# A change to a kernel

A Trainium2 kernel in raw Bass. Each change is traced through the code before it is run; then its result is given, and at the end why.

## The inputs

From the reference program:

~~~python
D_MODEL = 2048
BATCH = 1
SEQ = 128
DEPTH = 2
DEC_BATCH = 1
DEC_SEQ = 256
PAST_LEN = 128
GRID_W = 64
N_MIXERS = 2
N_NA_LAYERS = (DEPTH + 1) // 2
N_DN_LAYERS = DEPTH // 2
EPS = 1e-6
Q_BLOCK = 128
NA_HEADS = 16
NA_HEAD_DIM = D_MODEL // NA_HEADS
NA_WIDTH = NA_HEADS * NA_HEAD_DIM
NA_IN = 4 * NA_WIDTH
WIN_R = 8
WIN_C = 16
DN_K_HEADS = 16
DN_V_HEADS = 32
DN_HEAD_DIM = 128
DN_KEY_WIDTH = DN_K_HEADS * DN_HEAD_DIM
DN_VAL_WIDTH = DN_V_HEADS * DN_HEAD_DIM
DN_CONV_WIDTH = 2 * DN_KEY_WIDTH + DN_VAL_WIDTH
DN_IN = DN_CONV_WIDTH + DN_VAL_WIDTH + 4 * DN_V_HEADS
DN_CONV = 5
DN_CHUNK = 64
kernel_name = "hybrid_natten_deltanet_diffusion_step"
_drawn_inputs = setup_inputs
def setup_inputs(seed: int = 0) -> dict:
    key = jax.random.key(seed)
    ks = jax.random.split(key, 24)
    f32 = jnp.float32
    def nrm(k, shape, s=1.0):
        return jax.random.normal(k, shape, f32) * s
    dt = jnp.exp(jax.random.uniform(ks[19], (N_DN_LAYERS, 2, DN_V_HEADS), f32,
                                    jnp.log(1e-3), jnp.log(1e-1)))
    return {
        "x_prompt": nrm(ks[0], (BATCH, SEQ, D_MODEL)),
        "x_sample": nrm(ks[1], (DEC_BATCH, DEC_SEQ, D_MODEL)),
        "cache_na_k": nrm(ks[2], (DEC_BATCH, N_NA_LAYERS, PAST_LEN, NA_HEADS, NA_HEAD_DIM)),
        "cache_na_v": nrm(ks[3], (DEC_BATCH, N_NA_LAYERS, PAST_LEN, NA_HEADS, NA_HEAD_DIM)),
        "state_dn": nrm(ks[4], (DEC_BATCH, N_DN_LAYERS, 2, DN_V_HEADS, DN_HEAD_DIM, DN_HEAD_DIM), 0.1),
        "c": nrm(ks[5], (DEC_BATCH, D_MODEL)),
        "c_ctx": nrm(ks[6], (D_MODEL,)),
        "norm_w": 1.0 + nrm(ks[7], (DEPTH, D_MODEL), 0.02),
        "ada_w": nrm(ks[8], (DEPTH, D_MODEL, 3 * D_MODEL), 0.5 * D_MODEL ** -0.5),
        "ada_b": nrm(ks[9], (DEPTH, 3 * D_MODEL), 0.02),
        "na_w_in": nrm(ks[10], (N_NA_LAYERS, D_MODEL, NA_IN), D_MODEL ** -0.5),
        "na_w_out": nrm(ks[11], (N_NA_LAYERS, NA_WIDTH, D_MODEL), NA_WIDTH ** -0.5),
        "na_rpb": nrm(ks[12], (N_NA_LAYERS, NA_HEADS, 2 * WIN_R - 1, 2 * WIN_C - 1), 0.1),
        "dn_w_in": nrm(ks[13], (N_DN_LAYERS, D_MODEL, DN_IN), D_MODEL ** -0.5),
        "dn_conv_w": nrm(ks[14], (N_DN_LAYERS, DN_CONV, DN_CONV_WIDTH), DN_CONV ** -0.5),
        "dn_a_log": jnp.log(jax.random.uniform(ks[15], (N_DN_LAYERS, 2, DN_V_HEADS), f32, 1.0, 16.0)),
        "dn_dt_bias": jnp.log(jnp.expm1(dt)),
        "dn_norm_w": 1.0 + nrm(ks[16], (N_DN_LAYERS, DN_HEAD_DIM), 0.02),
        "dn_w_out": nrm(ks[17], (N_DN_LAYERS, DN_VAL_WIDTH, D_MODEL), DN_VAL_WIDTH ** -0.5),
        "final_norm_w": 1.0 + nrm(ks[18], (D_MODEL,), 0.02),
    }
def setup_inputs(seed=0):
    import zlib
    import numpy as np
    out = dict(_drawn_inputs(seed))
    spreads = {}
    factors = {'cache_na_k': 3.45,
     'cache_na_v': 2.822,
     'na_rpb': 64.0,
     'dn_norm_w': 27.072,
     'final_norm_w': 7.833}
    for name, (base, spread) in spreads.items():
        noise = np.random.default_rng([zlib.crc32(name.encode()), seed]).standard_normal(out[name].shape)
        drawn = base * np.exp(spread * noise) if base else spread * noise
        out[name] = __import__('jax').numpy.asarray(drawn.astype(out[name].dtype))
    for name, factor in factors.items():
        out[name] = (out[name] * factor).astype(out[name].dtype)
    return out
~~~

## The kernel

This version passes the check below. Parts that the changes do not touch are left out, as marked.

~~~python
from contextlib import ExitStack
import concourse.bass as bass
import numpy as np
from concourse import mybir
F32 = mybir.dt.float32
F32R = mybir.dt.float32r
ACT = mybir.ActivationFunctionType
ALU = mybir.AluOpType
AX_X = mybir.AxisListType.X
P = 128
D_MODEL = 2048
KT = D_MODEL // P
CTX = 128
LAT = 256
T = CTX + LAT
CHUNKS = T // P
# ... lines 17 to 20 left out
DN_K_HEADS = 16
# ... lines 22 to 31 left out
CONV_OUT = PADDED - 2 * PAD
# ... lines 33 to 39 left out
CONSTS = ["ident", "ones", "le", "ge", "gt", "lt", "near", "grid"]
def shape_constants():
# ... lines 42 to 46 left out
    tables = {"ident": m == i, "ones": m >= 0, "le": m <= i, "ge": m >= i, "gt": m > i, "lt": m < i,
              "near": m // 16 == i // 16, "grid": grid}
# ... lines 49 to 82 left out
        plan += plan_fill([], [k]) + [("ada", k)]
    return plan
NA_PLAN = (with_ada([0, 1, 2, 3, 4]) + [("scores",)] + with_ada([5, 6]) + [("values",)] + plan_fill([], [7])
           + [("turn_probs",), ("ada", 7), ("attend",)])
NEWTON = 3
INVERT = [["ct"], ["p2", "p2t"], ["p4", "p4t", "x1"], ["p8t", "x2"], ["x3"], ["xt0"]]
for _n in range(1, NEWTON + 1):
    INVERT += [[f"t{_n}"], [f"xn{_n}", f"xt{_n}"]]
INVERT += [["res"], ["xf"]]
READ_BY_SCALAR = {"p2", "p2t", "p4", "p4t", "p8t", "xt0"} | {f"x{a}{n}" for a in "nt" for n in range(1, NEWTON + 1)}
_last = [("invert", n) for n in range(5, len(INVERT) - 1)] + [("recall", "A"), ("invert", len(INVERT) - 1)]
_scan = [("apply", "0"), ("apply", "A"), ("state", "A"), ("state", "0"), ("recall", "B"), ("apply", "B"), ("out",)]
DN_PLAN = (plan_fill([("decay", 0), ("decay", 1), ("broad", 1), ("decay", 2), ("broad", 2)], [0, 1])
           + plan_fill([], [2, 3, 4]) + [("norms",)] + plan_fill([], [5]) + [("gram",)]
# ... lines 97 to 102 stand in the diff
        what, arg = item[0], item[1] if len(item) > 1 else None
        if what == "decay":
            made.append((f"decay{arg}", "act"))
        elif what == "broad":
            made.append((f"broad{arg}", "act"))
        elif what == "norms":
            made += [("ss0", "act"), ("ss1", "act")]
        elif what == "gram":
            made += [(f"gram{c}", "dve") for c in range(CHUNKS)]
        elif what == "values":
            made.append((f"values{arg}", "dve"))
        elif what == "invert":
            for c in range(CHUNKS):
                made += [(f"{p}_{c}", "act" if p in READ_BY_SCALAR else "dve") for p in INVERT[arg]]
        elif what in ("recall", "apply"):
            made.append((f"{what}{arg}", "act" if what == "apply" and arg == "B" else "dve"))
        elif what == "state":
            made.append((f"state{arg}", "act" if arg == "0" else "dve"))
# ... lines 121 to 124 left out
PRODUCT_AT = {name: n for n, (name, _) in enumerate(PRODUCTS)}
RING, RING_AT = 4, 2
assert len(PRODUCTS) % RING == 0
SCAN = {"0": (0, 0), "A": (1, 2), "B": (2, 1)}
def emit(nc, known, dram):
    steps = Steps(known)
    done = steps.done
    with ExitStack() as ctx:
# ... lines 133 to 136 left out
        banks = [ctx.enter_context(nc.psum_tensor(f"bank{n}", [P, 512], F32)) for n in range(8)]
# ... lines 138 to 144 left out
        K = {n: consts[:, j, :] for j, n in enumerate(CONSTS)}
# ... lines 146 to 155 left out
        TAB = [P, CHUNKS, 2, DN_V_HEADS]
# ... lines 157 to 159 left out
        bg = sb("bg", [P, CHUNKS, P])
        beta_now = sb("beta_now", [P, CHUNKS, 2, 2])
        g_now = sb("g_now", [P, CHUNKS, 2, 2])
# ... lines 163 to 188 left out
        V = region.take("V", [P, CHUNKS, P])
        gate_na = region.take("gate_na", [P, T])
        cache_k1 = region.take("cache_k1", [P, P])
# ... lines 192 to 194 left out
        probsT = region.take("probsT", [P, CTX + CHUNKS * LAT])
# ... lines 196 to 199 left out
        for c in range(CHUNKS):
            for name in ("mtr", "d", "e", "f", "g", "x"):
                inv[name, c] = region.take(f"inv_{name}{c}", [P, 4, P], F32R)
        overlay = Region(f32r_at - scratch_at)
        vn = {s: overlay.take(f"v_new{s}", [P, 4, P]) for s in "0AB"}
        vs = {s: overlay.take(f"v_state{s}", [P, 4, P]) for s in "0A"}
# ... lines 206 to 213 left out
        for c in range(CHUNKS):
            for name in ("c", "mt"):
                inv[name, c] = region.take(f"inv_{name}{c}", [P, 4, P])
        R = {"A": inv["mt", 1], "B": inv["mt", 2]}
# ... lines 218 to 220 left out
        dn_v = region.take("dn_v", [P, CHUNKS, 2, P])
        k_nat = region.take("k_nat", [P, CHUNKS, P])
        gram = region.take("gram", [P, 2, 2, P])
        decay = [region.take(f"decay{c}", [P, 4, P]) for c in range(CHUNKS)]
        q_dec = [None] + [region.take(f"q_dec{c}", [P, 4, P]) for c in (1, 2)]
        S = region.take("S", [P, 4, P])
# ... lines 227 to 248 left out
        def raw_wait(eng, phase, turn, k):
            n, _, per, _, _, _ = pos[phase]
            eng.wait_ge(raw_full[(n + k) % RAW_SLOTS], 16 * ((n + k) // RAW_SLOTS + 1) + turn * (16 * per // RAW_SLOTS))
            return (n + k) % RAW_SLOTS
        def split_place(phase, turn, k):
            n, m, per, split, _, _ = pos[phase]
# ... lines 255 to 259 left out
        def split_hi(act, phase, turn, k):
            raw_n, mk = split_place(phase, turn, k)
            _, _, per, split, _, _ = pos[phase]
# ... lines 263 to 274 left out
        def multiply(pe, phase, turn, k, part, hi, lo):
            raw_n, mk = split_place(phase, turn, k)
            _, m, per, split, t, tiles = pos[phase]
            tile, half = k // 2, k % 2
            bank = banks[(t + tile) % 2]
# ... lines 280 to 284 left out
            for j in range(part * each, (part + 1) * each):
# ... lines 286 to 288 left out
                nc.tensor.matmul(bank[:, 0:T], w_hi[:, slot, w], hi[:, kt, :], start=kt == 0, stop=False)
                nc.tensor.matmul(bank[:, 0:T], w_hi[:, slot, w], lo[:, kt, :], start=False, stop=False)
                last = nc.tensor.matmul(bank[:, 0:T], w_lo[:, slot, w], hi[:, kt, :], start=False, stop=kt == KT - 1)
            if part == FILL - 1:
                last.then_inc(s["halves_done"], 1)
        def tile_done(eng, phase, turn, tile):
            _, m, _, split, t, _ = pos[phase]
            eng.wait_ge(s["halves_done"], m + 2 * tile + 2 + turn * split)
            return banks[(t + tile) % 2]
        def tile_read(eng, phase, turn, tile):
            _, _, _, _, t, tiles = pos[phase]
# ... lines 300 to 302 left out
        def half_used(eng, phase, turn, k):
            n, _, per, _, _, _ = pos[phase]
            eng.wait_ge(consumed[(n + k) % RAW_SLOTS], (n + k) // RAW_SLOTS + 2 + turn * (per // RAW_SLOTS))
        def barrier(eng, me, phase):
            names = [p for p, _ in PHASES]
# ... lines 308 to 313 left out
        def ring(name):
            return banks[RING_AT + PRODUCT_AT[name] % RING]
        def ring_free(name):
            n = PRODUCT_AT[name] - RING
            before, reader = PRODUCTS[n]
            return reader, "v_newB" if before == "applyB" else before, n < 0
        def wait_steps(eng, turn, *which):
            latest = {}
            for engine, name, *back in which:
                at = steps.count(engine, name) - (steps.per_turn(engine) if back and back[0] else 0)
                latest[engine] = max(at, latest.get(engine, 0))
            for engine, at in latest.items():
                eng.wait_ge(steps.sems[engine], at + turn * steps.per_turn(engine) if steps.known else CREDIT)
# ... lines 327 to 348 left out
        def _(sp):
# ... lines 350 to 359 left out
        def _(pe):
            pe.sem_inc(s["tensor_steps"], CREDIT)
            pe.sem_inc(ada_used, 2)
            def sum_squares(pe, phase, turn):
                for k in range(KT):
                    wait_steps(pe, turn, ("act", f"square{k}"))
                    mm = nc.tensor.matmul(banks[2][:, 0:T], K["ones"], squares[:, k % 2, :], start=k == 0,
# ... lines 367 to 371 left out
            def ada_half(bank, weights, k):
                tile, half = k // 2, k % 2
                for j in range(HALF_K):
                    kt = half * HALF_K + j
                    mm = nc.tensor.matmul(bank[:, 2 * tile:2 * tile + 2], weights[:, j * P:(j + 1) * P],
                                          cond[:, kt, :], start=kt == 0, stop=kt == KT - 1)
                return mm
            def ada(pe, phase, turn):
                for g in range(2):
                    wait_steps(pe, turn, ("dve", f"mods{g}", 1))
                    for k in range(8):
                        slot = raw_wait(pe, phase, turn, 8 * g + k)
                        ada_half(banks[4 + g], raw[:, slot, :], k).then_inc(consumed[slot], 1)
            def na(pe, phase, turn):
                for item in NA_PLAN:
                    if item[0] == "part":
                        multiply(pe, phase, turn, item[1], item[2], h_hi, h_lo)
                    elif item[0] == "scores":
                        tile_read(pe, phase, turn, 1)
                        wait_steps(pe, turn, ("dve", "probsT1", 1))
                        mm = nc.tensor.matmul(banks[2][:, 0:CTX], qk[:, 0, 0:CTX], qk[:, 1, 0:CTX], start=True, stop=True)
                        done("pe", "scores0", mm)
                        wait_steps(pe, turn, ("dve", "y", 1), ("pool", "cache_k1"))
                        for r in range(2):
                            q = qk[:, 0, CTX + r * P:CTX + (r + 1) * P]
                            nc.tensor.matmul(banks[3 + r][:, 0:LAT], q, qk[:, 1, CTX:T], start=True, stop=True)
                            mm = nc.tensor.matmul(banks[3 + r][:, LAT:T], q, cache_k1[:], start=True, stop=True)
                            done("pe", f"scores{r + 1}", mm)
                    elif item[0] == "values":
                        tile_read(pe, phase, turn, 2)
                        wait_steps(pe, turn, ("act", "V", 1))
                        for c in range(CHUNKS):
                            mm = nc.tensor.transpose(banks[5][:, c * P:(c + 1) * P], vT[:, c * P:(c + 1) * P], K["ident"])
                        done("pe", "values", mm)
                    elif item[0] == "turn_probs":
                        wait_steps(pe, turn, ("pool", "probs2"), ("dve", "probsT0", 1))
                        nc.tensor.transpose(banks[6][:, 0:P], probs[:, 0:P], K["ident"])
                        def turned(bank, at, c):
                            for r in range(2):
                                src = probs[:, CTX + r * T + c * P:CTX + r * T + (c + 1) * P]
                                mm = nc.tensor.transpose(bank[:, at + r * P:at + (r + 1) * P], src, K["ident"])
                            return mm
                        done("pe", "probsT0", turned(banks[6], P, 0))
                        turned(banks[2], 0, 1)
                        done("pe", "probsT1", turned(banks[2], LAT, 2))
                    elif item[0] == "attend":
                        wait_steps(pe, turn, ("dve", "probsT1"), ("act", "V"), ("pool", "cache_v1"))
# ... lines 419 to 434 left out
            def ba(pe, phase, turn):
# ... lines 436 to 439 left out
                for c in range(CHUNKS):
                    mm = nc.tensor.transpose(banks[2][:, c * P:(c + 1) * P], bgT[:, c * P:(c + 1) * P], K["ident"])
                done("pe", "bg", mm)
                wait_steps(pe, turn, ("dve", "bg"))
                for n, masks in enumerate((("le", "ge"), ("gt", "lt"), ("ones", "ones"))):
                    for c in range(CHUNKS):
                        for d in range(2):
                            at = (c * 2 + d) * DN_V_HEADS
                            mm = nc.tensor.matmul(banks[3 + n][:, at:at + DN_V_HEADS], K[masks[d]],
                                                  bg[:, c, 64 + 32 * d:96 + 32 * d], start=True, stop=True)
                    done("pe", f"sums{n}", mm)
            def dn(pe, phase, turn):
                o_bank = [banks[6], banks[7]]
                for item in DN_PLAN:
# ... lines 454 to 456 left out
                    elif what == "decay":
                        wait_steps(pe, turn, ("pool", f"g_mask{arg}"), ring_free(f"decay{arg}"))
                        for d, mask in enumerate(("gt", "lt")):
                            mm = nc.tensor.matmul(ring(f"decay{arg}")[:, 2 * d * P:(2 * d + 2) * P], K[mask],
# ... lines 461 to 463 left out
                    elif what == "broad":
                        wait_steps(pe, turn, ring_free(f"broad{arg}"))
                        mm = nc.tensor.matmul(ring(f"broad{arg}")[:], K["ones"],
                                              g_mask[:].rearrange("p v i -> p (v i)"), start=True, stop=True)
                        done("pe", f"broad{arg}", mm)
                    elif what == "norms":
                        for n in range(2):
                            wait_steps(pe, turn, ("pool", f"square{n}"), ring_free(f"ss{n}"))
                            mm = nc.tensor.matmul(ring(f"ss{n}")[:, 0:T], K["ones"], qk_sq[:, n, :], start=True, stop=True)
                            done("pe", f"ss{n}", mm)
                    elif what == "gram":
                        for c in range(CHUNKS):
                            wait_steps(pe, turn, ring_free(f"gram{c}"), ("dve", "unit1"))
                            kT = dn_qk[:, 1, c * P:(c + 1) * P]
                            bank = ring(f"gram{c}")
                            nc.tensor.matmul(bank[:, 0:P], kT, kT, start=True, stop=True)
                            nc.tensor.matmul(bank[:, P:2 * P], kT, dn_qk[:, 0, c * P:(c + 1) * P], start=True, stop=True)
                            mm = nc.tensor.transpose(bank[:, 2 * P:3 * P], kT, K["ident"])
                            done("pe", f"gram{c}", mm)
                    elif what == "values":
                        wait_steps(pe, turn, ring_free(f"values{arg}"), ("act", f"conv{2 + arg}"))
                        for c in range(CHUNKS):
                            at = c * P + (PAD if c else 0)
                            mm = nc.tensor.transpose(ring(f"values{arg}")[:, c * P:(c + 1) * P],
                                                     conv[:, arg, at:at + P], K["ident"])
                        done("pe", f"values{arg}", mm)
                    elif what == "invert":
                        for c in range(CHUNKS):
                            invert(pe, turn, arg, c)
                    elif what == "recall":
                        if arg == "B":
                            wait_steps(pe, turn, ring_free("recallB"), ("dve", "stateA"))
                        else:
                            pe.wait_ge(s["state_in"], 16 * (turn + 1) + (16 * GROUP if phase == "dn1" else 0))
                            wait_steps(pe, turn, ring_free("recallA"))
                        for d in range(2):
                            c = SCAN[arg][d]
                            mm = nc.tensor.matmul(ring(f"recall{arg}")[:, 2 * d * P:(2 * d + 2) * P],
                                                  dn_qk[:, 1, c * P:(c + 1) * P],
                                                  S[:, 2 * d:2 * d + 2, :].rearrange("p v e -> p (v e)"),
                                                  start=True, stop=True)
                        done("pe", f"recall{arg}", mm)
                    elif what == "apply":
                        wait_steps(pe, turn, ring_free(f"apply{arg}"))
                        if arg == "0":
                            wait_steps(pe, turn, ("dve", "values1"))
                        else:
                            wait_steps(pe, turn, ("dve", f"recall{arg}"))
                        wait_steps(pe, turn, ("dve", f"xf_{CHUNKS - 1}"))
                        for u in range(4):
                            c = SCAN[arg][u // 2]
                            rhs = dn_v[:, 0, u % 2, :] if arg == "0" else R[arg][:, u, :]
                            mm = nc.tensor.matmul(ring(f"apply{arg}")[:, u * P:(u + 1) * P], inv["c", c][:, u, :],
                                                  rhs, start=True, stop=True)
                        done("pe", f"apply{arg}", mm)
                    elif what == "state":
                        wait_steps(pe, turn, ring_free(f"state{arg}"), ("dve", f"apply{arg}"))
                        if arg == "A":
                            outputs(pe, turn, "A")
                        for d in range(2):
                            mm = nc.tensor.matmul(ring(f"state{arg}")[:, 2 * d * P:(2 * d + 2) * P],
                                                  k_nat[:, SCAN[arg][d], :],
                                                  vs[arg][:, 2 * d:2 * d + 2, :].rearrange("p v e -> p (v e)"),
                                                  start=True, stop=True)
                        done("pe", f"state{arg}", mm)
                        if arg == "0":
                            outputs(pe, turn, "0")
                    elif what == "out":
                        outputs(pe, turn, "B")
                    elif what == "out_norm":
                        for v in range(2):
                            wait_steps(pe, turn, ring_free(f"on{v}"), ("act", f"o_sq{v}"))
                            mm = nc.tensor.matmul(ring(f"on{v}")[:, 0:T], K["ones"], o_sq[:, v, :], start=True, stop=True)
                            done("pe", f"on{v}", mm)
            def outputs(pe, turn, step):
                wait_steps(pe, turn, ("act", f"v_new{step}"), ("pool", "masked2"))
                if step != "0":
                    wait_steps(pe, turn, ("pool", "q_dec2"))
                if step == "A":
                    wait_steps(pe, turn, ("dve", "o_n1", 1))
                for v in range(2):
                    o = banks[6 + v]
                    for d in range(2):
                        c, u = SCAN[step][d], 2 * d + v
                        mm = nc.tensor.matmul(o[:, c * P:(c + 1) * P], vn[step][:, u, :], decay[c][:, u, :],
                                              start=step == "A" and d == 0, stop=False, skip_group_check=True)
                        if step != "0":
                            mm = nc.tensor.matmul(o[:, c * P:(c + 1) * P], S[:, u, :], q_dec[c][:, u, :],
                                                  start=False, stop=step == "B" and d == 1, skip_group_check=True)
# ... lines 553 to 611 stand in the diff
        def _(act):
            act.sem_inc(s["scalar_steps"], CREDIT)
            def squares_of_x(act, phase, turn):
                for k in range(KT):
                    if k >= 2:
                        wait_steps(act, turn, ("pe", f"squared{k - 2}"))
                    done("act", f"square{k}", nc.scalar.activation(squares[:, k % 2, :], x[:, k, :], ACT.Square))
                wait_steps(act, turn, ("pe", f"squared{KT - 1}"))
                done("act", "log", nc.scalar.activation(logs[:], banks[2][:, 0:T], ACT.Ln, bias=bias_eps[:, 0:1],
                                                        scale=1.0 / D_MODEL))
                wait_steps(act, turn, ("act", "log"))
                done("act", "rstd", nc.scalar.activation(rstd[:], logs[:], ACT.Exp, scale=-0.5))
            def start(act, phase, turn):
# ... lines 625 to 654 left out
            def na(act, phase, turn):
                for item in NA_PLAN:
                    if item[0] == "part" and item[2] == 0:
                        k = item[1]
                        split_hi(act, phase, turn, k + LOOKAHEAD)
                        if k == 2:
                            bank = tile_done(act, phase, turn, 0)
                            nc.scalar.activation(qk[:, 0, :], bank[:, 0:T], ACT.Copy, scale=SCALE).then_inc(s["evacuated"], 1)
                        elif k == 4:
                            bank = tile_done(act, phase, turn, 1)
                            wait_steps(act, turn, ("pool", "cache_k1"))
                            nc.scalar.activation(qk[:, 1, :], bank[:, 0:T], ACT.Copy).then_inc(s["evacuated"], 1)
                        elif k == 6:
                            bank = tile_done(act, phase, turn, 2)
                            wait_steps(act, turn, ("pool", "cache_v1"))
                            nc.scalar.activation(vT[:], bank[:, 0:T], ACT.Copy).then_inc(s["evacuated"], 1)
                    elif item[0] == "scores":
                        for r in range(3):
                            wait_steps(act, turn, ("dve", f"max{r}"))
                            wide = slice(0, CTX) if r == 0 else slice(0, T)
                            dst = probs[:, 0:CTX] if r == 0 else probs[:, CTX + (r - 1) * T:CTX + r * T]
                            if r == 0:
                                wait_steps(act, turn, ("pe", "probsT1", 1))
                            done("act", f"exp{r}", nc.scalar.activation(
                                dst, banks[2 + r][:, wide], ACT.Exp, bias=stats[:, 0, r:r + 1],
# ... lines 680 to 683 left out
                    elif item[0] == "turn_probs":
                        bank = tile_done(act, phase, turn, 3)
                        wait_steps(act, turn, ("dve", "y", 1))
                        nc.scalar.activation(gate_na[:], bank[:, 0:T], ACT.Silu).then_inc(s["evacuated"], 1)
# ... lines 688 to 694 left out
            def ba(act, phase, turn):
                for k in range(2):
                    split_hi(act, phase, turn, k + LOOKAHEAD)
                bank = tile_done(act, phase, turn, 0)
                done("act", "exp_b", nc.scalar.activation(bt[0:64, :], bank[0:64, 0:T], ACT.Exp, scale=-1.0))
                act.wait_ge(s["small_in"], 16 * SMALL_LOADS)
                nc.scalar.activation(bt2[64:128, :], bank[64:128, 0:T], ACT.Identity,
# ... lines 702 to 709 left out
                for n, dst in enumerate((neg_egc, beta_egl, egl)):
                    wait_steps(act, turn, ("pe", f"sums{n}"))
                    done("act", f"table{n}", nc.scalar.activation(dst[:].rearrange("p c d h -> p (c d h)"),
                                                                  banks[3 + n][:, 0:CHUNKS * 2 * DN_V_HEADS], ACT.Exp))
            def dn(act, phase, turn):
# ... lines 715 to 717 left out
                act.dma_start(S[:], dram["state"][bass.ds(head, 1)].rearrange("a p u e -> p (a u) e"))\
                    .then_inc(s["state_in"], 16)
                def copy(name, dst, src, *others):
                    wait_steps(act, turn, ("pe", name), *others)
                    done("act", name, nc.scalar.activation(dst, src, ACT.Copy))
                for item in DN_PLAN:
                    what, arg = item[0], item[1] if len(item) > 1 else None
                    if what == "part" and item[2] == 0:
                        split_hi(act, phase, turn, arg + LOOKAHEAD)
                        if arg in (2, 4, 6, 8):
                            j = arg // 2 - 1
                            bank = tile_done(act, phase, turn, j)
                            wait_steps(act, turn, ("dve", f"conv{(j + 2) % 4}", j < 2))
                            nc.scalar.activation(padded[:, j % 2, PAD:PAD + CTX], bank[:, 0:CTX], ACT.Copy)
                            nc.scalar.activation(padded[:, j % 2, LAT_AT:LAT_AT + LAT], bank[:, CTX:T], ACT.Copy)\
                                .then_inc(s["evacuated"], 1)
                    if what == "part" and item[2] == 2 and arg in (2, 4, 6, 8):
                        j = arg // 2 - 1
                        wait_steps(act, turn, ("dve", f"conv{j}"))
                        if j < 2:
                            wait_steps(act, turn, ("pe", "recallB", 1), ("pool", "q_dec2", 1))
# ... lines 739 to 743 left out
                    if what == "part" and item[2] == 1 and arg == 11:
                        bank = tile_done(act, phase, turn, 4)
                        nc.scalar.activation(y_row(2 * turn), bank[:, 0:T], ACT.Silu).then_inc(s["evacuated"], 1)
                    if what == "decay":
                        wait_steps(act, turn, ("pe", f"decay{arg}"), ("pe", "outB", 1))
                        done("act", f"decay{arg}", nc.scalar.activation(decay[arg][:].rearrange("p u i -> p (u i)"),
                                                                        ring(f"decay{arg}")[:], ACT.Exp))
                    elif what == "broad":
                        wait_steps(act, turn, ("pe", f"broad{arg}"))
                        done("act", f"broad{arg}", nc.scalar.activation(q_dec[arg][:].rearrange("p u i -> p (u i)"),
                                                                        ring(f"broad{arg}")[:], ACT.Exp))
                    elif what == "norms":
                        for n in range(2):
                            wait_steps(act, turn, ("pe", f"ss{n}"))
                            done("act", f"ss{n}", nc.scalar.activation(qk_rs[:, n, :], ring(f"ss{n}")[:, 0:T], ACT.Ln,
                                                                       bias=bias_eps[:, 0:1]))
                            wait_steps(act, turn, ("act", f"ss{n}"))
                            extra = {"bias": bias_eps[:, 1:2]} if n == 0 else {}
                            done("act", f"rs{n}", nc.scalar.activation(qk_rs[:, n, :], qk_rs[:, n, :], ACT.Exp,
                                                                       scale=-0.5, **extra))
                    elif what == "invert":
                        for c in range(CHUNKS):
                            for name in INVERT[arg]:
                                if name in READ_BY_SCALAR:
                                    slot = {"p2": "f", "p2t": "g", "p4": "d", "p4t": "e", "p8t": "f"}.get(
                                        name, "g" if name.startswith("xt") else "x")
                                    if name == "xt0":
                                        wait_steps(act, turn, ("dve", f"x1_{c}"))
                                    others = [("pe", f"xt{name[2:]}_{c}")] if name.startswith("xn") else []
                                    copy(f"{name}_{c}", inv[slot, c][:].rearrange("p u i -> p (u i)"),
                                         ring(f"{name}_{c}")[:], *others)
                    elif what == "apply":
                        wait_steps(act, turn, ("pe", f"apply{arg}"))
                        for u in range(4):
                            c, d = SCAN[arg][u // 2], u // 2
                            i = nc.scalar.activation(vn[arg][:, u, :], ring(f"apply{arg}")[:, u * P:(u + 1) * P],
                                                     ACT.Copy, scale=beta_now[:, c, d, u % 2:u % 2 + 1])
                        done("act", f"v_new{arg}", i)
                    elif what == "state" and arg == "0":
                        copy("state0", s_out[:].rearrange("p u e -> p (u e)"), ring("state0")[:])
                        wait_steps(act, turn, ("act", "state0"))
                        act.dma_start(dram["state_out"][bass.ds(head, 1)].rearrange("a p u e -> p (a u) e"), s_out[:])\
                            .then_inc(s["state_out"], 16)
                    elif what == "out_norm":
                        bank = tile_done(act, phase, turn, 5)
                        nc.scalar.activation(y_row(2 * turn + 1), bank[:, 0:T], ACT.Silu).then_inc(s["evacuated"], 1)
# ... lines 790 to 792 left out
                        for v in range(2):
                            wait_steps(act, turn, ("pe", f"on{v}"))
                            done("act", f"on{v}", nc.scalar.activation(o_rs[:, v, :], ring(f"on{v}")[:, 0:T], ACT.Ln,
# ... lines 796 to 814 left out
        def _(dve):
# ... lines 816 to 818 left out
            def start(dve, phase, turn):
# ... lines 820 to 822 left out
                done("dve", "twice", nc.vector.tensor_scalar(twice[:], K["ident"], 2.0, None, ALU.mult))
# ... lines 824 to 852 left out
            def na(dve, phase, turn):
                for item in NA_PLAN:
                    if item[0] == "part" and item[2] == 0:
                        split_lo(dve, phase, turn, item[1] + LOOKAHEAD)
                    elif item[0] == "scores":
                        for r in range(3):
# ... lines 859 to 866 left out
                            wide = slice(0, CTX) if r == 0 else slice(0, T)
                            done("dve", f"max{r}", nc.vector.tensor_reduce(stats[:, 0, r:r + 1], banks[2 + r][:, wide],
# ... lines 869 to 872 left out
                    elif item[0] == "turn_probs":
                        for n in range(2):
                            wait_steps(dve, turn, ("pe", f"probsT{n}"), ("pe", "attend", True))
                            dst = probsT[:, 0:CTX + LAT] if n == 0 else probsT[:, CTX + LAT:CTX + 3 * LAT]
                            src = banks[6][:, 0:CTX + LAT] if n == 0 else banks[2][:]
                            done("dve", f"probsT{n}", nc.vector.tensor_copy(dst, src))
# ... lines 879 to 893 left out
            def out(dve, phase, turn, last=False):
                layer = 0 if phase == "out0" else 1
                dve.wait_ge(s["x_in"], {"out0": 16, "outA": 32, "outB": 48}[phase])
                for k in range(4):
                    if not last or k + LOOKAHEAD < 4:
                        split_lo(dve, phase, turn, k + LOOKAHEAD)
                    if k % 2:
                        tile = k // 2
                        bank = tile_done(dve, phase, turn, tile)
                        m = 2 * turn + tile
                        for g, sl in ((0, slice(0, CTX)), (1, slice(CTX, T))):
                            xs = x[:, bass.ds(m, 1), sl].rearrange("p a t -> p (a t)")
                            gate = mods[:, bass.ds(m + (layer * 3 + 2) * KT, 1), g:g + 1].rearrange("p a b -> p (a b)")
                            i = nc.vector.scalar_tensor_tensor(xs, bank[:, sl], gate, xs, ALU.mult, ALU.add)
# ... lines 908 to 932 left out
            def dn(dve, phase, turn):
# ... lines 934 to 943 left out
                for item in DN_PLAN:
                    what, arg = item[0], item[1] if len(item) > 1 else None
                    if what == "part" and item[2] == 0:
                        split_lo(dve, phase, turn, arg + LOOKAHEAD)
                        if arg in (2, 4, 6, 8):
# ... lines 949 to 954 left out
                            for t in range(CONV):
                                w = conv_w[:, bass.ds(head, 1), j, t:t + 1].rearrange("p a b -> p (a b)")
                                src = padded[:, j % 2, t:t + CONV_OUT]
                                dst = conv[:, j % 2, :]
                                if t == 0:
                                    i = nc.vector.tensor_scalar(dst, src, w, None, ALU.mult)
                                else:
                                    wait_steps(dve, turn, ("dve", f"tap{j}{t - 1}"))
                                    i = nc.vector.scalar_tensor_tensor(dst, src, w, dst, ALU.mult, ALU.add)
                                done("dve", f"tap{j}{t}" if t < CONV - 1 else f"conv{j}", i)
                    elif what == "gram":
# ... lines 966 to 969 left out
                        for c in range(CHUNKS):
                            bank = ring(f"gram{c}")
                            if c:
                                wait_steps(dve, turn, ("pe", f"gram{c}"), ("dve", f"c{c - 1}"), ("pool", f"masked{c - 1}"))
                            else:
                                wait_steps(dve, turn, ("pe", "gram0"), ("pool", "masked2", True),
                                           ("pe", "stateA", True), ("pe", "state0", True))
                            for n, masks in enumerate((("lt", "gt"), ("le", "ge"))):
                                for d in range(2):
                                    nc.vector.tensor_tensor(gram[:, d, n, :], bank[:, n * P:(n + 1) * P], K[masks[d]], ALU.mult)
                            done("dve", f"gram{c}", nc.vector.tensor_copy(k_nat[:, c, :], bank[:, 2 * P:3 * P]))
# ... lines 981 to 986 left out
                    elif what == "values":
                        wait_steps(dve, turn, ("pe", f"values{arg}"))
                        done("dve", f"values{arg}", nc.vector.tensor_copy(
                            dn_v[:, :, arg, :], ring(f"values{arg}")[:, 0:T].rearrange("p (c e) -> p c e", c=CHUNKS)))
                    elif what == "invert":
                        for c in range(CHUNKS):
                            invert(dve, turn, arg, c)
                    elif what == "recall":
                        wait_steps(dve, turn, ("pe", f"recall{arg}"))
                        for u in range(4):
                            c = SCAN[arg][u // 2]
                            i = nc.vector.scalar_tensor_tensor(R[arg][:, u, :], ring(f"recall{arg}")[:, u * P:(u + 1) * P],
                                                               table(neg_egc, c, u // 2, u % 2), dn_v[:, c, u % 2, :],
                                                               ALU.mult, ALU.add)
                        done("dve", f"recall{arg}", i)
                    elif what == "apply" and arg != "B":
                        wait_steps(dve, turn, ("act", f"v_new{arg}"))
                        for u in range(4):
                            i = nc.vector.tensor_scalar(vs[arg][:, u, :], ring(f"apply{arg}")[:, u * P:(u + 1) * P],
                                                        table(beta_egl, SCAN[arg][u // 2], u // 2, u % 2), None, ALU.mult)
                        done("dve", f"apply{arg}", i)
                    elif what == "state" and arg == "A":
                        wait_steps(dve, turn, ("pe", "stateA"), ("pe", "outA"))
                        for u in range(4):
                            i = nc.vector.scalar_tensor_tensor(S[:, u, :], S[:, u, :],
                                                               table(egl, SCAN["A"][u // 2], u // 2, u % 2),
                                                               ring("stateA")[:, u * P:(u + 1) * P], ALU.mult, ALU.add)
# ... lines 1014 to 1019 left out
            def invert(dve, turn, stage, c):
                wide = [P, 4, P]
                ident = K["ident"].unsqueeze(1).broadcast_to(wide)
                near = K["near"].unsqueeze(1).broadcast_to(wide)
                two = twice[:].unsqueeze(1).broadcast_to(wide)
                def psum(name):
                    wait_steps(dve, turn, ("pe", f"{name}_{c}"))
                    return ring(f"{name}_{c}")[:].rearrange("p (u i) -> p u i", u=4)
                if stage == 0:
                    src = psum("ct")
                    done("dve", f"mt{c}", nc.vector.tensor_tensor(inv["mt", c][:], src, ident, ALU.add))
                    done("dve", f"ct_{c}", nc.vector.tensor_tensor(inv["e", c][:], src, near, ALU.mult))
                for name in INVERT[stage]:
                    if name in ("x1", "x2", "x3"):
                        src = psum(name)
                        done("dve", f"{name}_{c}", nc.vector.tensor_tensor(inv["x", c][:], src, inv["x", c][:].bitcast(F32),
                                                                          ALU.add))
                        wait_steps(dve, turn, ("dve", f"{name}_{c}"))
                    elif name[0] == "t" or name == "res":
                        src = psum(name)
                        done("dve", f"{name}_{c}", nc.vector.scalar_tensor_tensor(
                            inv["d", c][:], src, -1.0, ident if name == "res" else two, ALU.mult, ALU.add))
                    elif name == "xf":
                        src = psum(name)
                        done("dve", f"xf_{c}", nc.vector.tensor_tensor(inv["c", c][:], src, inv["x", c][:].bitcast(F32), ALU.add))
# ... lines 1045 to 1052 left out
        def _(pool):
            pool.sem_inc(s["pool_steps"], CREDIT)
            def lone():
                pool.sem_inc(s["pool_waits"], 1)
            def start(pool, phase, turn):
                pool.wait_ge(s["small_in"], 16 * SMALL_LOADS)
                for r in range(2):
                    grid = K["grid"][:, 0:GRID_W].unsqueeze(1).broadcast_to([P, NA_HEADS * ROWS, GRID_W])
# ... lines 1061 to 1066 left out
            def na(pool, phase, turn):
# ... lines 1068 to 1077 left out
                done("pool", "cache_k1", nc.gpsimd.tensor_copy(
                    cache_k1[:], cache_k[:, bass.ds(turn, 1), :].rearrange("p a k -> p (a k)")))
# ... lines 1080 to 1109 left out
            def dn(pool, phase, turn):
                grp = 0 if phase == "dn0" else GROUP
                head = turn + grp
                def masks(c, name, pe_name, back):
                    wait_steps(pool, turn, ("pe", pe_name, back), ("dve", "g_now"))
                    lone()
                    for u in range(4):
                        d, v = u // 2, u % 2
                        i = nc.gpsimd.tensor_scalar(g_mask[:, u, :], K["le" if d == 0 else "ge"],
# ... lines 1119 to 1121 left out
                for item in DN_PLAN:
# ... lines 1123 to 1130 left out
                    elif what == "gram":
                        for c in range(CHUNKS):
                            wait_steps(pool, turn, ("dve", f"c{c}"))
                            near = K["near"].unsqueeze(1).broadcast_to([P, 4, P])
                            ident = K["ident"].unsqueeze(1).broadcast_to([P, 4, P])
# ... lines 1136 to 1139 left out
                            done("pool", f"near{c}", nc.gpsimd.tensor_tensor(inv["d", c][:], inv["c", c][:], near, ALU.mult))
                            wait_steps(pool, turn, ("pool", f"near{c}"))
                            done("pool", f"x0{c}", nc.gpsimd.tensor_tensor(inv["x", c][:], ident,
# ... lines 1143 to 1147 left out
                    elif what == "invert" and arg == 0:
                        for c in range(CHUNKS):
                            wait_steps(pool, turn, ("dve", f"mt{c}"))
                            lone()
                            done("pool", f"mtr{c}", nc.gpsimd.tensor_copy(inv["mtr", c][:], inv["mt", c][:]))
# ... lines 1153 to 1166 left out
def layouts(a):
# ... lines 1168 to 1187 left out
    state = a["state_dn"][0, 0].reshape(2, DN_K_HEADS, 2, P, P)
# ... lines 1189 to 1191 left out
    return {
# ... lines 1193 to 1205 left out
        "state": state.transpose(1, 3, 0, 2, 4).reshape(DN_K_HEADS, P, 4, P),
# ... lines 1207 to 1209 left out
def build(nc, shapes):
    def declare(nc):
        dram = {n: nc.dram_tensor(f"in_{n}", shape, F32, kind="ExternalInput").ap() for n, shape in shapes.items()}
        dram |= {n: nc.dram_tensor(f"out_{n}", shape, F32, kind="ExternalOutput").ap() for n, shape in OUTS.items()}
# ... lines 1214 to 1218 left out
def kernel(**inputs):
# ... lines 1220 to 1226 left out
    state = got["out_state_out"].reshape(DN_K_HEADS, P, 2, 2, P).transpose(2, 0, 3, 1, 4)
    return (np.ascontiguousarray(y[None, :CTX]), np.ascontiguousarray(y[None, CTX:]),
            np.ascontiguousarray(got["out_k_out"].transpose(2, 0, 1)[None, None]),
            np.ascontiguousarray(got["out_v_out"].transpose(2, 0, 1)[None, None]),
            np.ascontiguousarray(state.reshape(1, 1, 2, DN_V_HEADS, P, P)))
~~~

## The check

Each version is built for the chip and then run in the instruction-level simulator with its race detector on. The run must end, and the outputs must be finite and agree with the reference within bounds. A version can fail by a data race, a semaphore race, a deadlock, NaN or inf, wrong values, a read of memory that it has not written, or a refusal by the build. The simulator fills memory that was never written with NaN and refuses most reads of bytes that still belong to an earlier tile.

## Change 1, to the kernel above

~~~diff
--- before.py
+++ after.py
@@ -97,6 +97,16 @@
            + plan_fill([("invert", 0), ("invert", 1)], [6]) + [("values", 0)]
            + plan_fill([("invert", 2), ("invert", 3), ("invert", 4)], [7, 8]) + [("values", 1)]
            + plan_fill(_last + _scan, [9, 10, 11]) + [("out_norm",)])
+INVERT_OPERANDS = {"p2": ("e", "d"), "p2t": ("d", "e"), "p4": ("g", "f"), "p4t": ("f", "g"), "x1": ("g", "x"),
+                   "p8t": ("d", "e"), "x2": ("e", "x"), "x3": ("f", "x"), "t": ("mtr", "x"), "xn": ("g", "d"),
+                   "xt": ("d", "g"), "xf": ("g", "d")}
+INVERT_NEEDS = {"ct": [("dve", "c")], "p2": [("pool", "near"), ("dve", "ct_")], "p2t": [],
+                "p4": [("act", "p2t_")], "p4t": [], "x1": [("pool", "x0")],
+                "p8t": [("act", "p4t_")], "x2": [("dve", "x1_")], "x3": [("act", "p8t_"), ("dve", "x2_")],
+                "xt0": [("dve", "x3_")], "res": [("act", f"xt{NEWTON}_")], "xf": [("dve", "res_")]}
+for _n in range(1, NEWTON + 1):
+    INVERT_NEEDS |= {f"t{_n}": [("act", f"xt{_n - 1}_"), ("pool", "mtr")], f"xn{_n}": [("dve", f"t{_n}_")],
+                     f"xt{_n}": []}
 def dn_products():
     made = []
     for item in DN_PLAN:
@@ -553,59 +563,30 @@
                 done("pe", f"out{step}", mm)
             def invert(pe, turn, stage, c):
                 g = {n: inv[n, c] for n in ("c", "mt", "mtr", "d", "e", "f", "g", "x")}
+                def out_of(name):
+                    wait_steps(pe, turn, ring_free(f"{name}_{c}"), *[(e, f"{n}{c}") for e, n in INVERT_NEEDS[name]])
+                    return ring(f"{name}_{c}")
                 def four(name, lhs, rhs, wide=False):
-                    wait_steps(pe, turn, ring_free(f"{name}_{c}"))
+                    bank = out_of(name)
                     for u in range(4):
-                        a, b = g[lhs][:, u, :], g[rhs][:, u, :]
-                        if wide:
-                            b = b.bitcast(F32)
-                        mm = nc.tensor.matmul(ring(f"{name}_{c}")[:, u * P:(u + 1) * P], a, b, start=True, stop=True)
+                        b = g[rhs][:, u, :]
+                        mm = nc.tensor.matmul(bank[:, u * P:(u + 1) * P], g[lhs][:, u, :], b.bitcast(F32) if wide else b,
+                                              start=True, stop=True)
                     done("pe", f"{name}_{c}", mm)
                 def turned(name, src):
-                    wait_steps(pe, turn, ring_free(f"{name}_{c}"))
+                    bank = out_of(name)
                     for u in range(4):
                         a = g[src][:, u, :]
-                        if src == "x":
-                            a = a.bitcast(F32)
-                        mm = nc.tensor.transpose(ring(f"{name}_{c}")[:, u * P:(u + 1) * P], a, K["ident"])
+                        mm = nc.tensor.transpose(bank[:, u * P:(u + 1) * P], a.bitcast(F32) if src == "x" else a, K["ident"])
                     done("pe", f"{name}_{c}", mm)
-                if stage == 0:
-                    wait_steps(pe, turn, ("dve", f"c{c}"))
-                    turned("ct", "c")
-                elif stage == 1:
-                    wait_steps(pe, turn, ("pool", f"near{c}"), ("dve", f"ct_{c}"))
-                    four("p2", "e", "d")
-                    four("p2t", "d", "e")
-                elif stage == 2:
-                    wait_steps(pe, turn, ("act", f"p2t_{c}"), ("pool", f"x0{c}"))
-                    four("p4", "g", "f")
-                    four("p4t", "f", "g")
-                    four("x1", "g", "x")
-                elif stage == 3:
-                    wait_steps(pe, turn, ("act", f"p4t_{c}"), ("dve", f"x1_{c}"))
-                    four("p8t", "d", "e")
-                    four("x2", "e", "x")
-                elif stage == 4:
-                    wait_steps(pe, turn, ("act", f"p8t_{c}"), ("dve", f"x2_{c}"))
-                    four("x3", "f", "x")
-                elif stage == 5:
-                    wait_steps(pe, turn, ("dve", f"x3_{c}"))
-                    turned("xt0", "x")
-                elif stage < len(INVERT) - 2:
-                    n, second = (stage - 6) // 2 + 1, (stage - 6) % 2
-                    if not second:
-                        wait_steps(pe, turn, ("act", f"xt{n - 1}_{c}"), ("pool", f"mtr{c}"))
-                        four(f"t{n}", "mtr", "x")
+                for name in INVERT[stage]:
+                    if name in ("ct", "xt0"):
+                        turned(name, "c" if name == "ct" else "x")
+                    elif name == "res":
+                        four(name, "mt", "x", wide=True)
                     else:
-                        wait_steps(pe, turn, ("dve", f"t{n}_{c}"))
-                        four(f"xn{n}", "g", "d")
-                        four(f"xt{n}", "d", "g")
-                elif stage == len(INVERT) - 2:
-                    wait_steps(pe, turn, ("act", f"xt{NEWTON}_{c}"))
-                    four("res", "mt", "x", wide=True)
-                else:
-                    wait_steps(pe, turn, ("dve", f"res_{c}"))
-                    four("xf", "g", "d")
+                        kind = name if name in INVERT_OPERANDS else name.rstrip("0123456789")
+                        four(name, *INVERT_OPERANDS[kind])
             run(pe, "pe", {"start": start, "ada": ada, "na": na, "out0": out, "norm1": sum_squares, "ba": ba,
                            "dn0": dn, "outA": out, "dn1": dn, "outB": out, "norm2": sum_squares})
         @block.scalar
~~~

### Trace

1. The hunks, in order.
   - Hunk 1 adds `INVERT_OPERANDS`, names of the SBUF slots (`mtr d e f g x`), and `INVERT_NEEDS`, names of the steps to wait for, one entry per product.
   - Hunk 2a adds `out_of(name)`, one merged wait (`ring_free` plus the needs) that returns the ring bank, one of banks 2 to 5.
   - Hunk 2b lets `four` and `turned` use that bank; the bitcast moves inline.
   - Hunk 2c removes the stage ladder with its waits at the head of each stage. A loop over `INVERT[stage]` replaces it.

2. Name lookup. `p2`, `p2t`, `p4`, `p4t`, `x1`, `p8t`, `x2`, `x3` and `xf` are direct keys. `t1`, `xn1` and `xt1` are not, and `rstrip` of digits gives `t`, `xn`, `xt`, which are keys. `ct` and `xt0` go to `turned`, and `res` goes to `four` with `wide=True`. The pairs equal the old ones: `p2` (e,d), `x3` (f,x), `t` (mtr,x), `xf` (g,d). `INVERT_NEEDS` has every name: twelve literal keys and nine from the loop for n = 1 to 3. Step names form as `c0`, `near0`, `ct_0`, `x00`, `mtr0`, `xt0_0`, all matching the `done` names. No KeyError arises.

3. Do the merged waits lose anything? `wait_steps` holds the maximum per engine in `latest` and waits once per engine. A wait for the larger count implies the smaller, so merging `ring_free` with the needs is equivalent to two waits. Product order stays `for c ... for name in INVERT[arg]`, the order in which `dn_products` numbers banks. Closed by `for name in INVERT[stage]`.

4. Operand readiness, product by product.
   - `p2` waits `near` (d) and `ct_` (e); `p2t` reads the same two and follows on the same queue, whose instructions wait in order.
   - `p4` waits act `p2t_`. ScalarE counts `p2_` before `p2t_` on the same semaphore, so f and g are filled.
   - `x1` reads g and x, and waits pool `x0`.
   - `p8t` waits act `p4t_`, which covers `p4_`: d and e filled.
   - `x2` reads e and x, with `x1_` waited for; `x3` waits `p8t_` and `x2_`.
   - `t1` waits `xt0_` and `mtr`; `xn1` waits `t1_`; `res` waits `xt3_`; `xf` waits `res_`.
   Every read-after-write on the tensor queue closes.

5. The removed waits also ordered later writers behind earlier readers, so each moved wait needs a check. Two moved: `("dve", x1_)` from before `p8t` to before `x2`, and `("pool", x0)` from before `p4` to before `x1`.

6. The first: does a write depend on `x1_` coming before `p8t`? ScalarE's copy of `p8t` goes to slot `f`. Readers of f are `p4` and `p4t`, which precede `p8t` on TensorE; the Trainium skill's TensorE page says matmuls start and complete in program order, and the copy waits `("pe", "p8t_c")`. VectorE's `x1` step touches x and its ring bank only, and that bank is guarded by `ring_free`. Closed.

7. The second: does a write depend on `x0` coming before `p4`? ScalarE's copy of `p4` goes to slot `d`: `"p4": "d"`. That copy waits only for `("pe", "p4_c")`. Slot d is written by Pool: `near{c}` puts `inv["c", c] * near` into `inv["d", c]`. Pool then runs `wait_steps(pool, turn, ("pool", f"near{c}"))` and issues `x0{c}` with output `inv["x", c]`, first input `ident`, and its second input on line 1143, which is left out. The wait on Pool's own `near{c}` directly before `x0` has one printed product to protect, namely slot d; x is not produced by `near`. So `x0` is taken to read d.
   Old chain: Pool `x0{c}` read d, then TensorE waited `x0{c}`, then `p4`, then ScalarE wrote d. The new `p4` needs only `[("act", "p2t_")]`, so that link is gone.

8. Does another path still order them? Pool issues, in the `gram` item, near0, x00, near1, x01, near2, x02, with unseen `masked` steps among them. All count on one `pool_steps` semaphore.
   - Chunk 0: `p2_1` waits near1, whose count includes x00. Stage 1 finishes all chunks before stage 2, so `p4_0` comes after it. Closed.
   - Chunk 1: `p2_2` waits near2, whose count includes x01. Closed.
   - Chunk 2: `p2_2` waits near2 only, and x02 comes after near2. Stage 2 for TensorE is p4_0, p4t_0, x1_0 (waits x00), p4_1, p4t_1, x1_1 (waits x01), p4_2. None of these counts reaches x02. The first wait that does is `x1_2`, two products after `p4_2`.

9. Could `ring_free(p4_2)` bring it? Within stage 2, `p4_2` is position 6, and four earlier is position 2, `x1_0`, read by VectorE. VectorE's `x1_0` waits `("pe", "x1_0")`, hence Pool through near2 (TensorE passed that wait at `p2_2`), not x02.
   The other engines: `invert` on VectorE has no printed Pool wait. In its `gram` item the waits are `masked{c - 1}`, up to masked1 in this turn, and masked2 only with the previous-turn flag. ScalarE's `copy` for `p2_2`, `p2t_2` and `p4_2` waits TensorE alone, since `others` is empty for them.
   `mtr` follows x02 on Pool, but its TensorE wait sits at `t1`, stage 6. TensorE's `masked2` and `q_dec2` waits sit in `outputs`, later still. The left-out lines 739 to 743 and 949 to 954 belong to the convolution; no printed line carries x02 into `p4_2`.

10. So for chunk 2 the pair is: Pool's `x02` reading `inv_d2`, and ScalarE's `p4_2` copy writing `inv_d2`. Both depend on near2, and nothing printed orders them with each other. In time x02 issues soon after near2, while ScalarE's write needs several matmul groups and copies first, so the values probably come out right. A race detector looks for the missing order, and the pair recurs in every turn of `dn0` and `dn1`.

11. Remaining places. Slot x: Pool's x02 writes x, and the first TensorE read, `x1_2`, waits for it; VectorE's `x1_2` update waits for TensorE. Slot e: ScalarE's `p4t` copy overwrites e after `p2` and `p2t` have read it on TensorE. Slot g: `xt0` is written by ScalarE behind `("dve", x1_c)`, and `x1` is the last reader of the old g. The dtypes into matmul are unchanged: f32r pairs, with `wide` for `res` only. No cycle appears, because the new waits are a subset of the old ones or are placed later.

12. Weighing. Deadlock, bad names and wrong operands close in steps 2 to 4 and 11. The one fault is the lost write-after-read order on `inv["d", 2]` between Pool's `x02` and ScalarE's `p4_2`, caused by moving `("pool", "x0")` from `p4` to `x1`. It rests on line 1143 reading slot d, which the wait on `near{c}` supports strongly. The forecast is a data race in SBUF on the first `dn0` turn.

Verdict before the run: it fails with a data race (chance of passing: 13 in 100).

### Result

The version failed with a data race.

~~~text
RaceCondition: Single-core race (core 0)
WRITE(inv_d2_82) without proper synchronization with prior op READ(inv_d2_82) which is Pool instruction #320, but this WRITE is only synchronized with Pool instructions through #319.
Prior Instruction I-7311 :  PL TensorTensor wait:S[pool_steps]>=R[Pool_tmp_7308] out=[dt.float32r@inv_x2_86_set:[[512, 128], [1, 512]]] in=[dt.float32@consts_set:[[1024, 128], [0, 4], [1, 128]], dt.float32@inv_d2_82_set:[[512, 128], [1, 512]]] op=AluOpType.subtract  update:S[pool_steps]++1
Current Instruction I-4105 : ACT Activation wait:S[tensor_steps]>=R[Activation_tmp_4102] out=[dt.float32r@inv_d2_82_set:[[512, 128], [1, 512]]] in=[dt.float32@bank4_set:[[512, 128], [1, 512]], 0, 1, 0] func=ActivationFunctionType.Copy  update:S[scalar_steps]++1
Prior Instruction Traceback:
  File 
~~~

## Trying a fix

Step 7 of the trace found this fault: Pool instruction #320 is `x02`, which reads `inv_d2_82`. ScalarE's `p4_2` copy from bank4 overwrites that slot, synchronized with Pool only through #319. The message confirms the read. `p4` must again wait for `("pool", "x0")`.

~~~diff
--- before.py
+++ after.py
@@ -102,5 +102,5 @@
                    "xt": ("d", "g"), "xf": ("g", "d")}
 INVERT_NEEDS = {"ct": [("dve", "c")], "p2": [("pool", "near"), ("dve", "ct_")], "p2t": [],
-                "p4": [("act", "p2t_")], "p4t": [], "x1": [("pool", "x0")],
+                "p4": [("act", "p2t_"), ("pool", "x0")], "p4t": [], "x1": [],
                 "p8t": [("act", "p4t_")], "x2": [("dve", "x1_")], "x3": [("act", "p8t_"), ("dve", "x2_")],
                 "xt0": [("dve", "x3_")], "res": [("act", f"xt{NEWTON}_")], "xf": [("dve", "res_")]}
~~~

`p4_c` now waits for Pool's `x0{c}`, so ScalarE's write of slot d follows Pool's read. `x1_c` comes later on the same TensorE queue and inherits the wait for slot x. This wait stood there in the passing kernel, so it adds no new deadlock cycle and no count changes. The remaining risk is the wait for `x1_` moved from `p8t` to `x2`; slots f and x and the ring banks stay ordered, so a pass is likely. Chance of passing: 94 in 100.

The patched version passed the check.

The run confirms that the wait restored to `p4` cures the fault and shows no second one; the patched version was not run on a chip. It gives up one part of the change, the later wait for `x0`. The `p4` and `p4t` matmuls, which read only f and g, wait for `x0` again, more order than the ScalarE copy alone needs. The tables and the wait for `x1_` moved to `x2` stay.

## Why change 1 failed

The deciding rule is in the message: a write must be synchronised with the prior read. Before the change, the stage 2 head wait for `x0{c}` protected slot d, though `p4` itself does not read what `x0` writes. The Trainium skill's overview page says that engines run in parallel and synchronise only through semaphores, and calls unsynchronised access a real hazard. A chip is therefore exposed; whether it would ever show wrong values was not tried, since the version was not run on one.

The trace in hindsight. Step 8 decided it, by following the Pool counts chunk by chunk up to `p4_2`. Step 5's "Two moved" holds on a recount: the old stage 4 waited `("dve", f"x2_{c}")`, and that stays with `x3`, its only product, so it did not move.

Step 7 rested on a left-out line for the second operand of `x0`, and said so; the message's input list now settles that it is slot d. Step 9's doubt over unseen lines is settled too: none of them ordered the copy behind that read. The trace named no second fault, and the patched version showed none.

To carry over. When a wait placed ahead of several products is moved to the one product that reads the awaited result, check whether it also kept a later engine's overwrite behind the awaited step's own reads, and try the last chunk, where no following chunk's wait covers it.
